# A change to a kernel

A Trainium2 kernel in Tile. Each change is traced through the code before it is run; then its result is given, and at the end why.

## The inputs

From the reference program:

~~~python
D_MODEL = 1024
BATCH = 1
SEQ = 256
DEPTH = 2
HEAD_DIM = 64
N_Q_HEADS = 8
N_KV_HEADS = 2
GQA_GROUP = N_Q_HEADS // N_KV_HEADS
ATTN_WIDTH = N_Q_HEADS * HEAD_DIM
KV_WIDTH = N_KV_HEADS * HEAD_DIM
QKV_COLS = ATTN_WIDTH + 2 * KV_WIDTH
CONV_WIDTH = D_MODEL - ATTN_WIDTH
IN_COLS = QKV_COLS + 3 * CONV_WIDTH
D_FF = 2752
BLOCK = 128
WINDOW = 128
N_BUCKETS = 32
MAX_DISTANCE = 128
GRID_W = 64
ROPE_THETA = 10000.0
SHORT_K = 3
HYENA_EMB = 33
HYENA_FILTER_WIDTH = 64
HYENA_MIN_DECAY = math.log(1e-2) / 0.3
HYENA_MAX_DECAY = math.log(1e-2) / 1.5
EPS = 1e-6
NEG_INF = -1e30
N_EVEN = (DEPTH + 1) // 2
N_ODD = DEPTH // 2
DEPTH_2 = 1
MEM_LEN = 256
LRU_WIDTH = 512
LRU_BLOCKS = 8
LRU_BLOCK = LRU_WIDTH // LRU_BLOCKS
CONV_WIDTH_2 = 4
LRU_C = 8.0
MLA_HEADS = 8
QK_NOPE = 64
QK_ROPE = 32
QK_HEAD = QK_NOPE + QK_ROPE
V_DIM = 64
Q_LORA = 256
KV_LORA = 128
MLA_WIDTH = MLA_HEADS * V_DIM
Q_BLOCK = 128
MIX_WIDTH = LRU_WIDTH + MLA_WIDTH
OFF_Y = LRU_WIDTH
MEM_HEADS = 4
def setup_inputs(seed=0):
    out = dict(first_inputs(seed))
    for name, value in second_inputs(seed + 1).items():
        if name != "x":
            out[name + "_2"] = value
    return out
def setup_inputs(seed=0):
    import zlib
    import numpy as np
    out = dict(_drawn_inputs(seed))
    spreads = {}
    factors = {'rel_table': 3.23,
     'norm_g': 3.282,
     'a_qk_g': 8.0,
     'a_sink': 8.0,
     'b_conv_b': 7.248,
     'c_qk_g': 8.0,
     'd_conv_b': 4.168,
     'd_f_b1': 4.389,
     'd_f_b2': 4.673,
     'd_f_b3': 3.906,
     'd_f_freq': 7.364,
     'lru_b_a_2': 64.0,
     'lru_b_i_2': 64.0,
     'q_a_norm_2': 2.679,
     'mla_q_norm_2': 3.827,
     'mla_k_norm_2': 2.885,
     'mem_attn_norm_2': 8.0,
     'mem_norm_2': 8.0,
     'mem_q_norm_2': 8.0,
     'mem_k_norm_2': 8.0,
     'ffn_conv_b_2': 64.0,
     'lru_conv_b_2': 3.65,
     'lru_out_norm_2': 4.334,
     'mla_out_norm_2': 4.944,
     'ffn_norm_2': 8.0}
    for name, (base, spread) in spreads.items():
        noise = np.random.default_rng([zlib.crc32(name.encode()), seed]).standard_normal(out[name].shape)
        drawn = base * np.exp(spread * noise) if base else spread * noise
        out[name] = __import__('jax').numpy.asarray(drawn.astype(out[name].dtype))
    for name, factor in factors.items():
        out[name] = (out[name] * factor).astype(out[name].dtype)
    return out
~~~

## The kernel

This version passes the check below. Parts that the changes do not touch are left out, as marked.

~~~python
import math
from contextlib import ExitStack
import numpy as np
import concourse.bass as bass
import concourse.bacc as bacc
import concourse.tile as tile
from concourse import mybir
from concourse.bass_utils import run_bass_kernel_spmd
F32 = mybir.dt.float32
F32R = mybir.dt.float32r
I32 = mybir.dt.int32
AF = mybir.ActivationFunctionType
ALU = mybir.AluOpType
AX = mybir.AxisListType.X
PSUM = bass.MemoryType.PSUM
DRAM = bass.MemoryType.DRAM
P = 128
T = 256
# ... lines 19 to 25 left out
VECS = [
# ... lines 27 to 29 left out
    ("ffn_norm", 8), ("lru_conv_w", 32), ("lru_conv_b", 8), ("lru_b_a", 8), ("lru_b_i", 8),
# ... lines 31 to 41 left out
MATS = ["ident", "ones", "rotm", "rotc"]
def _shape_constants():
# ... lines 44 to 46 left out
    mats["ident"][i, i] = 1
# ... lines 48 to 54 left out
            mats["rotm"][m + 16, m] = -1
        else:
            mats["rotm"][m - 16, m] = 1
    sel6 = np.zeros((8, 6, P), f32)
    for h in range(8):
# ... lines 60 to 68 stand in the diff
    row, col = (t // 64).astype(f32), (t % 64).astype(f32)
    half = 32
    inv = (f32(10000.0) ** (-np.arange(0, half, 2, dtype=f32) / f32(half))).astype(f32)
    ang = np.concatenate([row[:, None] * inv, col[:, None] * inv], axis=1)
    rope = np.stack([np.cos(ang.astype(np.float64)), np.sin(ang.astype(np.float64))]).astype(f32)
    rope = np.tile(rope.transpose(2, 0, 1), (4, 1, 1)).reshape(P, 2 * T)
# ... lines 75 to 79 left out
    onehot = np.zeros((33, 512), f32)
    for j in range(512):
        onehot[bucket[j] if n[j] <= 128 else 32, j] = 1
    onehot[:, 511] = 0
    onehot[32, 511] = 1
    L = T
    tt = np.linspace(0.0, 1.0, L, dtype=f32)[:, None]
# ... lines 87 to 89 left out
    z = np.concatenate([tt, np.cos(fw).astype(f32), -np.sin(fw).astype(f32)], axis=1)
    zT = np.ascontiguousarray(z.T)
    deltas = np.abs(np.linspace(math.log(1e-2) / 0.3, math.log(1e-2) / 1.5, 512, dtype=f32))
    decay = np.exp((-tt * deltas).astype(np.float64)).astype(f32)
# ... lines 94 to 98 left out
    full = np.concatenate([Fr, Fi], axis=1)
# ... lines 100 to 102 left out
    Gr = wgt[:, None] * np.cos(th[:256].T)
    Gi = -wgt[:, None] * np.sin(th[:256].T)
    Gi[0] = np.cos(np.pi * np.arange(256)) / 512
    G = np.concatenate([Gr, Gi], axis=0)
    def tiles(a):
# ... lines 108 to 114 stand in the diff
PE_GROUPS = (2,)
M_SECS = [1, 0, 2, 4, 3, 5, 7, 6, 8]
def _pack(inp):
    f32 = np.float32
    out = {}
    def slabs(w):
        k, n = w.shape
        return w.reshape(k // P, P, n // P, P).transpose(2, 1, 0, 3).reshape(n // P, P, k // P * P)
    def stream(blocks):
        blocks = np.stack(blocks)
        pad = -len(blocks) % 8
        if pad:
            blocks = np.concatenate([blocks, np.zeros((pad, P, P), f32)])
        return blocks.reshape(-1, 8, P, P).transpose(0, 2, 1, 3).reshape(-1, P, 1024)
    def nk_stream(w):
        k, n = w.shape
        kp = -(-k // P) * P
        if kp != k:
            w = np.concatenate([w, w[2 * k - kp:]])
        b = w.reshape(kp // P, P, n // P, P).transpose(2, 0, 1, 3).reshape(-1, P, P)
        return stream(list(b))
    def pairs(a, b):
        return np.stack([a, b], axis=1).reshape(-1, P, 1024)
    def ffn(w1, w3, w2):
        a, b = slabs(w1[:, :2688]), slabs(w3[:, :2688])
        tail = slabs(np.concatenate([w1[:, 2688:], w3[:, 2688:]], axis=1))
        return [pairs(a, b), tail, nk_stream(w2)]
    hq = np.concatenate([np.r_[j * 64:(j + 1) * 64, (j + 4) * 64:(j + 5) * 64] for j in range(4)])
    eo = np.r_[0:64:2, 1:64:2]
    hq_eo = np.concatenate([np.r_[j * 64 + eo, (j + 4) * 64 + eo] for j in range(4)])
# ... lines 145 to 148 left out
    for l in range(2):
        ws += ffn(f1[l, 0], f3[l, 0], f2[l, 0])
        wi = w_in[l]
        if l == 0:
            ws.append(slabs(np.concatenate([wi[:, 512:640], wi[:, :512][:, hq], wi[:, 640:768]], axis=1)))
            u = slabs(wi[:, 768:])
            ws.append(u.reshape(3, 4, P, 1024)[[1, 2, 0]].transpose(1, 0, 2, 3).reshape(12, P, 1024))
        else:
            ws.append(slabs(np.concatenate(
                [wi[:, 512:640][:, k_eo], wi[:, :512][:, hq_eo], wi[:, 640:768]], axis=1)))
            u = slabs(wi[:, 768:]).reshape(3, 4, P, 1024)
# ... lines 160 to 162 left out
        ws.append(slabs(np.concatenate([wo[:512][hq], wo[512:]], axis=0)))
        ws += ffn(f1[l, 1], f3[l, 1], f2[l, 1])
    wi = inp["w_in_2"][0]
    ws.append(slabs(np.concatenate([wi[:, 1024:1408]] + [wi[:, 1408:1440]] * 4, axis=1)))
    ws.append(slabs(wi[:, :512]))
    uq = inp["w_uq_2"][0].reshape(256, 8, 96)
    uq = np.concatenate([uq[:, :, :64].reshape(256, 512),
                         uq[:, [0, 2, 1, 3, 4, 6, 5, 7], 64:].reshape(256, 256)], axis=1)
    ukv = inp["w_ukv_2"][0].reshape(128, 8, 128)
    ukv = np.concatenate([ukv[:, :, :64].reshape(128, 512), ukv[:, :, 64:].reshape(128, 512)], axis=1)
    bl = list(ukv.reshape(P, 8, P).transpose(1, 0, 2))
    bl += list(uq.reshape(2, P, 6, P).transpose(2, 0, 1, 3).reshape(12, P, P))
# ... lines 175 to 178 left out
    ws.append(mkv[:, 512:].reshape(4, 2, P, 512).transpose(0, 2, 1, 3).reshape(4, P, 1024))
    wo = inp["w_out_2"][0]
    ws.append(slabs(np.concatenate([wo[512:], wo[:512]], axis=0)))
# ... lines 182 to 186 left out
    out["wst"] = np.concatenate(ws)
    ms = []
    for l in range(2):
        m = np.ascontiguousarray(inp["w_mod"][l].T).reshape(9, 8, P, 1024)
        m = m[M_SECS].reshape(18, 4, P, 1024)
        if l == 0:
            for g in PE_GROUPS:
                o = M_SECS[g // 2] * D + g % 2 * 512
                m[g] = inp["w_mod"][0][:, o:o + 512].reshape(4, 2, P, 512).transpose(0, 2, 1, 3).reshape(4, P, 1024)
        ms.append(m.reshape(72, P, 1024))
    out["mst"] = np.concatenate(ms)
    def cols(a):
        return np.ascontiguousarray(a.reshape(-1, P).T)
    def rep(a):
        return np.tile(a.reshape(-1), P // a.size).reshape(P, 1)
# ... lines 202 to 207 left out
    v = {
        "norm_g": cols(inp["norm_g"]), "c": cols(inp["c"]), "b_mod": cols(inp["b_mod"]),
        "a_qg": rep(inp["a_qk_g"][0, 0]), "a_kg": rep(inp["a_qk_g"][0, 1]),
        "c_qg": rep(inp["c_qk_g"][0, 0][eo]), "c_kg": rep(inp["c_qk_g"][0, 1][eo]),
        "b_conv_w": cols(inp["b_conv_w"][0]), "b_conv_b": cols(inp["b_conv_b"][0]),
        "d_conv_w": cols(inp["d_conv_w"][0]), "d_conv_b": cols(inp["d_conv_b"][0]),
        "d_skip": cols(inp["d_skip"][0]),
        "f_b": pad(np.stack([inp["d_f_b1"][0], inp["d_f_b2"][0], inp["d_f_b3"][0]], axis=1)),
        "f_freq": pad(inp["d_f_freq"][0][:, None]),
# ... lines 217 to 223 stand in the diff
        "lru_out_norm": cols(inp["lru_out_norm_2"]), "mla_out_norm": cols(inp["mla_out_norm_2"]),
        "mem_qn": cols(inp["mem_q_norm_2"]), "mem_kn": cols(inp["mem_k_norm_2"]),
        "ffn_conv_w": cols(inp["ffn_conv_w_2"][0]), "ffn_conv_b": cols(inp["ffn_conv_b_2"][0]),
        "inv2": rep(inv2),
    }
    out["vec"] = np.concatenate([v[n] for n, _ in VECS], axis=1)
    def xt(a):
        return np.ascontiguousarray(a.reshape(T, 8, P).transpose(2, 1, 0).reshape(P, 8 * T))
    out["x"] = xt(inp["x"])
    out["mem"] = xt(inp["mem_2"])
    out["c"] = np.ascontiguousarray(inp["c"].reshape(1, D))
    out["pos"] = np.ascontiguousarray(inp["positions_2"].reshape(1, T))
    sk = inp["a_sink"][0].reshape(2, 4).T
    out["sink"] = np.ascontiguousarray(np.repeat(sk[:, :, None], 2, axis=2).reshape(1, 16))
# ... lines 238 to 240 left out
    for gi, nm in enumerate(("lru_w_a_2", "lru_w_i_2")):
        w = inp[nm][0]
        for b in range(8):
            o = (b % 2) * 64
            g[o:o + 64, b // 2, :, gi, o:o + 64] = w[:, b].transpose(1, 0, 2)
    out["lruw"] = g.reshape(P, -1)
    out.update(_shape_constants())
    small = np.zeros((64, 448), f32)
    small[:33, :T] = out.pop("zT")
# ... lines 250 to 253 left out
BASE = dict(P_MLA=-0.25, P_LRU=0.0, P_PAIR=0.0, P_MEMK=0.0, URG=0.2, AHEAD=1, LPEN=0.3, MPEN=0.6, RPEN=-0.1, DEBT=0.3)
# ... lines 255 to 271 left out
class Job:
    def __init__(self, gen, t, pen):
        self.gen, self.t, self.pen = gen, t, pen
# ... lines 275 to 277 left out
class Sched:
# ... lines 279 to 283 left out
    def spawn(self, gen, pen=0.0):
        j = Job(gen, self.cur.t if self.cur else 0.0, pen)
# ... lines 286 to 325 left out
    def put(self, ring, *tiles):
        ring.free += [(self.cur.t, b) for b in tiles]
        while ring.waiting and len(ring.free) >= ring.waiting[0][1]:
            j, n = ring.waiting.pop(0)
            self.pull(j, self.take(j, ring, n))
    def charge(self, e, cost, early=0.0, cols=0.0):
# ... lines 332 to 351 left out
    def run(self, main):
        while main.end.t is None:
            best = None
            for j in self.ready:
                hop = 0.0 if j.eng is None or (j.eng == j.want == "pe") else self.SAME if j.eng == j.want else self.CROSS
                pen = (j.pen() if callable(j.pen) else j.pen) + j.shift + j.shifts[j.want]
# ... lines 358 to 366 left out
class Engine:
    def __init__(self, sched, name, eng):
        self.sched, self.name, self.eng = sched, name, eng
    def __getattr__(self, op):
        f = getattr(self.eng, op)
        def call(*args, **kw):
# ... lines 373 to 379 left out
            early, cols = 0.0, 0.0
            if self.name == "pe":
                if args[1].dtype == F32R:
                    c, cols = max(0.107, n / 2400) + 0.0026, n
                else:
                    c, cols = max(4 * n / 2400, 0.216), 4 * n
# ... lines 386 to 401 left out
def _body(tc, ins, out, ctx, dbg=None):
# ... lines 403 to 406 left out
    spawn, fire, put = S.spawn, S.fire, S.put
# ... lines 408 to 410 left out
    const = ctx.enter_context(tc.tile_pool(name="const", bufs=1))
# ... lines 412 to 414 left out
    def tl(pool, shape, dt=F32, phase=0):
        uid[0] += 1
        n = 1
        for d in shape[1:]:
            n *= d
        full = -(-(n + phase) // 32) * 32
        if full == n or n == 20 or pool is psp or pool is dram:
            return pool.tile(shape, dt, tag=f"u{uid[0]}", name=f"u{uid[0]}")
        t = pool.tile([shape[0], full], dt, tag=f"u{uid[0]}", name=f"u{uid[0]}")[:, phase:phase + n]
        if len(shape) > 2:
            names = "abcd"[:len(shape) - 1]
            t = t.rearrange(f"p ({' '.join(names)}) -> p {' '.join(names)}", **dict(zip(names, shape[1:])))
        return t
    def moving(pool, n, cols=T):
# ... lines 429 to 436 left out
    xh, xl = moving(const, 8, T + 2), moving(const, 8, T + 2)
# ... lines 438 to 444 left out
    sc = ring(const, 12, [P, T])
    sm = ring(const, 24, [P, 20])
    mmr = ring(psp, 3, [P, 512])
    chb = ring(psp, 5, [P, 512])
    def V(name, i=0, n=1):
        o = VOFF[name][0] + i
        return vec0[:, o:o + n] if o < NVEC0 else vec1[:, o - NVEC0:o - NVEC0 + n]
    ident, ones = mat0[:, :P], mat0[:, P:]
# ... lines 453 to 455 left out
    def tok(t):
        return slice(t * P, (t + 1) * P)
    def halves(b):
        return b.rearrange("p (a b) -> p a b", a=2)
# ... lines 460 to 553 left out
    def tune(name):
        return TUNE.get((S.stage, name), BASE[name])
# ... lines 556 to 560 left out
        pe.matmul(ps, h, mh, start=first, stop=False)
        pe.matmul(ps, h, ml, start=False, stop=False)
        pe.matmul(ps, lo, mh, start=False, stop=last)
# ... lines 564 to 570 left out
    def slab_mms(n, mh, ml, cols, done, kev, parts=(range(7), (7,)), dst=None, pen=None):
        s = 0
        while s < n:
            g = min(n, 3) if s == 0 else 1
            held = []
            for pi, part in enumerate(parts):
                for j in range(g):
                    if pi == 0:
                        ps, = yield mmr, 1
                        w = yield from take()
                        held.append((ps, w))
                    ps, w = held[j]
                    for k in part:
                        yield kev[k]
                        yield "pe"
                        if dst is None:
                            first, last, o = pi == 0 and k == part[0], pi == len(parts) - 1 and k == part[-1], 0
                        else:
                            first, last, o = k == part[0], k == part[-1], dst[pi]
                        mm3(ps[:, o:o + cols], w, k, mh[:, k, :cols], ml[:, k, :cols], first, last)
                    if pi == len(parts) - 1:
                        put(hlr, w)
                        spawn(done(s + j, ps), pen(s + j) if pen else 0.0)
            s += g
    def block_mms(outs, mh, ml, done, kev, pen=0.0, both=None):
# ... lines 596 to 615 left out
        for tt in range(2):
# ... lines 617 to 622 left out
        for tt in range(2):
# ... lines 624 to 635 left out
    def rsqrt(r, s, width, tiles, after=None, urgent=True):
# ... lines 637 to 641 left out
        pen, job.pen = job.pen, tune("RPEN") if urgent else 0.0
# ... lines 643 to 659 left out
        job.pen = pen
# ... lines 661 to 664 left out
        for tt, c in enumerate((c0, c1)):
# ... lines 666 to 669 left out
    class Norm:
# ... lines 671 to 732 left out
        def feed(self, k, src, pen=0.0):
            spawn(self.scale(k, src), pen)
            spawn(self.square(src), pen)
        def kev(self, shift=None):
            return [self.need(k) for k in range(8)]
# ... lines 738 to 766 left out
    def gain_vec(name, rows=True):
        n = Norm(V(name, 0, 8), xh, xl)
        n.rows = rows
# ... lines 770 to 798 left out
    def ffn(l, i, nm, nxt):
        with tc.tile_pool(name=f"ffn{l}{i}", bufs=1) as sp:
            gh, gl = moving(sp, 22), moving(sp, 21)
            kev = [Event() for _ in range(22)]
            st = {j: Event() for j in range(21)}
            sl = {}
            def done(s, ps):
# ... lines 806 to 835 left out
                else:
# ... lines 837 to 842 left out
                    yield from split(gh[:, j], gl[:, j], t, kev[j])
# ... lines 844 to 848 left out
            yield from slab_mms(43, xh, xl, T + 2, done, nm.kev())
            gate = yield from gate_mod(l, 2 * i, 0.5)
            nx = yield from nxt()
            yield from block_mms([(n, range(22)) for n in range(8)], gh, gl,
                                 lambda n, ps: residual(n, ps, gate, nx), kev, both=21)
        return nx
    def v_transpose(src, dst):
        b, = yield chb, 1
        ps = halves(b)
        yield "pe"
        for kt in range(2):
            pe.transpose(ps[:, kt, :P], src[:, tok(kt)], ident)
        yield "act"
        act.activation(dst, ps[:, :, :P], AF.Copy)
        put(chb, b)
    def weigh(pr, prs, pts, vn, o0, flip=False):
# ... lines 865 to 867 left out
        for e in range(2):
            ps = halves(bs[e])
            yield "pe"
            for qt in range(2):
                for kt in range(2):
                    pe.transpose(ps[:, kt, tok(qt)], p4[:, e, qt, tok(kt)], ident)
        put(prs, pr)
        for e in range(2):
            ps = halves(bs[e])
            yield "act"
            if flip:
                for qt in range(2):
                    act.activation(pt[e][:, :, tok(qt)], ps[:, :, tok(qt)][:, :, ::-1], AF.Copy)
            else:
                act.activation(pt[e], ps, AF.Copy)
# ... lines 883 to 891 left out
    def attend(scores, scol, prs, pts, vn, o0, ev=None):
# ... lines 893 to 895 left out
        yield from scores([halves(b) for b in bs])
        tm = yield sm, 3
        mx, nm, den = (t[:, :4].rearrange("p (e q) -> p e q", e=2) for t in tm)
        for e in range(2):
            yield "dve"
            dve.tensor_reduce(mx[:, e], halves(bs[e]), AX, ALU.max)
# ... lines 902 to 906 left out
        for e in range(2):
            yield "act"
            for q in range(2):
                act.activation(p4[:, e, q], halves(bs[e])[:, q], AF.Exp, scale=scol[:, e, q:q + 1],
                               bias=nm[:, e, q:q + 1], accum_out=den[:, e, q:q + 1])
# ... lines 912 to 920 left out
    def head_roots(r, sqs, sels, width, nm=None, rest=None):
# ... lines 922 to 926 left out
        for tt in range(2):
            for i, (sq, sel) in enumerate(zip(sqs, sels)):
                pe.matmul(b[:, tt * n:(tt + 1) * n], sq[:, tok(tt)], sel, start=(i == 0), stop=(i == len(sqs) - 1))
        if rest is not None:
            for tt in range(2):
                pe.matmul(b[:, 2 * n + tt:2 * n + tt + 1], rest[0][:, tok(tt)], rest[1], start=True, stop=True)
# ... lines 933 to 942 left out
    def scaled_roots(r, b, n, width, nm, rest):
        tv, t2 = yield sm, 2
        yield "dve"
        dve.tensor_tensor(t2[:, :2], nm.cols[:, :2], nm.cols[:, :2], ALU.mult)
# ... lines 947 to 952 left out
        put(sm, t2)
        yield from rsqrt(r[:, :2 * n], tv[:, :2 * n], width, sm, (sm, tv))
    def head_rows(b, r, heads):
        w = P // len(heads[0])
        yield "pe"
# ... lines 958 to 971 stand in the diff
            kev = [Event() for _ in range(8)]
            tq = [tl(sp, [P, T]) for _ in range(4)]
            qf = [tl(sp, [P, T]) for _ in range(4)]
            kk = tl(sp, [P, T])
            b6 = tl(sp, [P, 6])
            g2 = tl(sp, [P, 1])
# ... lines 978 to 985 stand in the diff
            nc.gpsimd.dma_start(gt, bass.AP(fscr.tensor, fscr.offset, [[1, P], [512, 8], [1, 384]]))
            for _, z in zp.free:
                nc.vector.memset(z[:, 0:T + 2:T + 1], 0.0)
            k_ev, v_ev = Event(), Event()
            sq_ev = [Event() for _ in range(4)]
# ... lines 991 to 993 left out
            def pair(j):
# ... lines 995 to 998 left out
                for qt in range(2):
                    yield "pe"
                    for e in range(2):
                        r = slice(64 * e, 64 * e + 64)
                        pe.matmul(halves(bs[e])[:, qt], qf[j][r, tok(qt)], kk[r], start=True, stop=True)
                tm = yield sm, 4
                mx, nm_, den, es = (t[:, :4].rearrange("p (e q) -> p e q", e=2) for t in tm)
                for e in range(2):
                    yield "dve"
                    for qt in range(2):
                        c0 = P if qt == 0 else 0
                        dve.tensor_tensor_reduce(
                            out=p4[:, e, qt], in0=halves(bs[e])[:, qt], in1=gt[:, j + 4 * e, c0:c0 + T], scale=0.125,
# ... lines 1012 to 1019 left out
                for e in range(2):
                    for qt in range(2):
                        act.activation(p4[:, e, qt], p4[:, e, qt], AF.Exp, bias=nm_[:, e, qt:qt + 1],
# ... lines 1023 to 1032 left out
                yield from split(mh[:, j], ml[:, j], ob[:, :T], kev[j])
                put(chb, ob)
            def queries():
                sqs = []
                for j in range(4):
                    yield sq_ev[j]
# ... lines 1039 to 1051 stand in the diff
                                                 b[:, tok(qt)], ALU.add, ALU.mult)
                    put(chb, b)
                    yield from pair(j)
# ... lines 1055 to 1061 stand in the diff
                    sq, = yield sc, 1
                    yield "act"
                    act.activation(sq, kk, AF.Square, bias=b6[:, 0:1])
                    r, = yield sm, 1
                    yield from head_roots(r, [sq], [rowsel(0)[:, 0:2]], 64)
                    b, = yield chb, 1
                    yield from head_rows(b, r, [(0, 1), (2, 3)])
                    put(sm, r)
                    yield "dve"
                    dve.tensor_tensor(g2, V("a_qg"), V("a_kg"), ALU.mult)
# ... lines 1072 to 1075 left out
                elif s < 5:
# ... lines 1077 to 1080 left out
                    act.activation(sq, tq[j], AF.Square, bias=b6[:, s:s + 1])
                    st["sq", j] = sq
                    fire(sq_ev[j])
                elif s == 5:
# ... lines 1085 to 1087 left out
                    act.activation(t, t, AF.Identity, bias=b6[:, 5:6])
# ... lines 1089 to 1091 left out
                else:
# ... lines 1093 to 1097 left out
                    if w == 0:
                        yield "act"
                        act.activation(t, t, AF.Identity, bias=b)
# ... lines 1101 to 1104 left out
                    if w == 1:
# ... lines 1106 to 1112 left out
                        act.activation(t, z[:, 0:T], AF.Identity, scale=V("b_conv_w", ct), bias=V("b_conv_b", ct))
                        for tap in (1, 2):
                            yield "dve"
                            dve.scalar_tensor_tensor(t, z[:, tap:tap + T], V("b_conv_w", 4 * tap + ct), t,
# ... lines 1117 to 1128 left out
                    yield from split(mh[:, 4 + ct], ml[:, 4 + ct], c, kev[4 + ct])
# ... lines 1130 to 1133 left out
            yield from slab_mms(18, xh, xl, T + 2, done, nm.kev())
            gate = yield from gate_mod(0, 1, 1.0)
            nx = yield from nxt()
            yield from slab_mms(8, mh, ml, T, lambda n, ps: residual(n, ps, gate, nx), kev,
                                parts=((4, 5, 6, 7, 0, 1, 2), (3,)))
            yield q.end
        return nx
    def mixer_cd(nm, nxt):
        with tc.tile_pool(name="cd", bufs=1) as sp:
            mh, ml = moving(sp, 8), moving(sp, 8)
            kev = [Event() for _ in range(8)]
# ... lines 1145 to 1147 left out
            rope = tl(sp, [P, 2, T])
# ... lines 1149 to 1157 left out
            nc.gpsimd.dma_start(rope, ins["rope"])
            nc.gpsimd.dma_start(dft, ins["dftf"])
            nc.gpsimd.dma_start(dg, ins["dftg"])
# ... lines 1161 to 1168 left out
            def rotations():
                yield "dve"
                dve.tensor_scalar(rotg[0], rotc, V("c_qg"), None, ALU.mult)
                dve.tensor_scalar(rotg[1], rotc, V("c_kg"), None, ALU.mult)
                fire(rot_ev)
            def turn(t, b, g, rg):
                sq, = yield sc, 1
                yield "act"
                act.activation(sq, t, AF.Square, bias=b)
# ... lines 1178 to 1322 left out
            yield from slab_mms(18, xh, xl, T + 2, done, nm.kev())
            gate = yield from gate_mod(1, 1, 1.0)
            nx = yield from nxt()
            yield from slab_mms(8, mh, ml, T, lambda n, ps: residual(n, ps, gate, nx), kev,
                                parts=((0, 1, 2, 3), (4, 5, 6), (7,)))
# ... lines 1328 to 1352 left out
    def hyena_spectrum(sp, small, fw4, dec, df, small_ev, big_ev):
        zT = small[:33, :T]
# ... lines 1355 to 1358 left out
        hcur = zT
# ... lines 1360 to 1362 left out
        dve.tensor_scalar(fb[:64, :3], V("f_b", 0, 3)[:64], V("f_freq")[:64], None, ALU.mult)
        for i in range(3):
# ... lines 1365 to 1369 left out
            act.activation(h, b[:64, :T], AF.Identity, scale=V("f_freq")[:64], bias=fb[:64, i:i + 1])
# ... lines 1371 to 1381 left out
        for tt in range(2):
            for half in range(2):
                b, = yield chb, 1
                yield "pe"
                pe.matmul(b, hcur[:, tok(tt)], w4[:, half], start=True, stop=True)
                yield "dve"
                dve.tensor_tensor(kf[:, half, tt], b, dec[:, tt], ALU.mult)
                put(chb, b)
            if tt == 0:
# ... lines 1391 to 1396 left out
        sums = spawn(tap_sums(kf, sq))
        for m in range(4):
            b, = yield chb, 1
            for tt in range(2):
                yield "pe"
                pe.matmul(b, df[:, tt, tok(m)], kf[:, m // 2, tt], start=(tt == 0), stop=(tt == 1))
            yield "act"
            act.activation(kspec[:, m], b, AF.Copy)
# ... lines 1405 to 1407 left out
        for tt in range(2):
            pe.matmul(b[:1], df[:, tt, T:T + 1], kf[:, 0, tt], start=(tt == 0), stop=(tt == 1))
        yield "act"
        act.activation(kspec[:, 4], kspec[:, 0], AF.Copy)
        act.activation(kspec[0:1, 4], b[:1], AF.Copy)
# ... lines 1413 to 1416 left out
    def tap_sums(kf, sq):
        for i in range(4):
            half, tt = divmod(i, 2)
            yield "act"
            act.activation(sq[min(i, 1)], kf[:, half, tt], AF.Square)
# ... lines 1422 to 1426 left out
        for ct in range(4):
            pe.matmul(b[:, ct:ct + 1], sq[0][:, tok(ct)], ones[:, 0:1], start=True, stop=True)
        yield from rsqrt(kgain, b[:, :4], 2.0, sm, (chb, b))
    def hybrid_mixer(nm, nxt, mem, memk, memv):
        mh, ml = mem.h, mem.lo
        with tc.tile_pool(name="hyb", bufs=1) as sp:
            kr = tl(sp, [P, T])
            prs, pts = Ring([]), ring(sp, 3, [P, 2, T])
            q6 = [tl(sp, [P, T]) for _ in range(6)]
            k6 = [tl(sp, [P, T]) for _ in range(6)]
            vn = tl(sp, [P, 2, 512])
# ... lines 1438 to 1445 stand in the diff
            ig = tl(sp, [P, 8, T])
            gy = [tl(sp, [P, T]) for _ in range(4)]
            latents = tc.tile_pool(name="latents", bufs=1)
            lp = latents.__enter__()
            cq = [tl(lp, [P, T]) for _ in range(3)]
            cnh, cnl = moving(lp, 3), moving(lp, 3)
            nc.gpsimd.dma_start(lw, ins["lruw"][:, 0:1024])
# ... lines 1453 to 1461 left out
            n_mla = Norm(V("mla_out_norm", 0, 4), mh[:, 0:4], ml[:, 0:4], 512)
            n_q, n_kv = (Norm(V("q_a_norm", 0, 2), cnh[:, 0:2], cnl[:, 0:2], 256),
                         Norm(V("kv_a_norm"), cnh[:, 2:3], cnl[:, 2:3], 128))
            n_lru.uses, n_mla.uses = 4, 8
            n_q.rows = n_kv.rows = False
            def kv_free():
                st["kvn"] = st.get("kvn", 0) + 1
                if st["kvn"] == 2:
                    put(sm, n_kv.cols)
# ... lines 1471 to 1482 left out
            def rope_key():
# ... lines 1484 to 1489 left out
                dve.tensor_scalar(kr, kr, V("mla_kr"), None, ALU.mult)
                yield from swing(kr, kr)
                fire(E("kr"))
            def key_roots():
# ... lines 1494 to 1499 left out
                yield from head_roots(r, sqs, [rowsel(t) for t in range(4)], 96, n_kv, (st.pop("sqr"), hot))
                r2, = yield sc, 1
                yield "dve"
                r4 = r2[:, :32].rearrange("p (t v h) -> p v t h", t=2, v=2)
                dve.tensor_tensor(r4[:, 0], by_token(r, 8), spread_heads(n_kv.cols, 8), ALU.mult)
# ... lines 1505 to 1518 stand in the diff
                    fire(E("k", i))
# ... lines 1520 to 1526 stand in the diff
                    yield E("qsq", t)
                    sqs.append(st.pop(("sq", "q", t)))
                r, = yield sm, 1
                yield from head_roots(r, sqs, [rowsel(t) for t in range(6)], 96, n_q)
                yield "dve"
                dve.scalar_tensor_tensor(by_token(scol, 8), by_token(r, 8), 96 ** -0.5, spread_heads(n_q.cols, 8),
                                         ALU.mult, ALU.mult)
                put(sm, r, n_q.cols)
                fire(E("scol"))
            def pair(t):
# ... lines 1537 to 1539 left out
                def scores(pss):
                    for qt in range(2):
                        yield "pe"
                        for e in range(2):
                            a = slice(64 * e, 64 * e + 64)
                            pe.matmul(pss[e][:, qt], q6[t][a, tok(qt)], k6[t][a], start=True, stop=False)
                        yield "pe"
                        for e in range(2):
                            b0 = 64 * e + 32 * (t % 2)
                            b = slice(b0, b0 + 32)
                            pe.matmul(pss[e][:, qt], q6[r][b, tok(qt)], k6[r][b], start=False, stop=True,
                                      tile_position=(b0, 0))
# ... lines 1552 to 1554 left out
                act.activation(q6[t], ob[:, :T], AF.Copy)
# ... lines 1556 to 1558 left out
            def latent(n, ps):
# ... lines 1560 to 1566 left out
                dve.tensor_scalar(dst, ps[:, :T], V("mla_kn") if n < 4 else V("mla_qn") if t < 4 else V("mla_qr"),
# ... lines 1568 to 1573 left out
            def gate(b, c, d):
                ct = 2 * b + c
                i = ct * 2 + d
                for k in range(4):
                    o = (0 if d == 0 else 3) + k
                    w = V("lru_conv_w", d * 16 + k * 4 + ct)
                    if k == 0:
                        yield "act"
                        act.activation(xc[:, i], xr[:, ct, o:o + T], AF.Identity, scale=w, bias=V("lru_conv_b", d * 4 + ct))
                    else:
# ... lines 1584 to 1601 stand in the diff
                act.activation(xc[:, i], rg[:, i], AF.Tanh, scale=hlam[:, d * 4 + ct:d * 4 + ct + 1])
                st["ng"] = st.get("ng", 0) + 1
                if st["ng"] == 8:
                    fire(E("gates"))
            def recur():
                yield E("gates")
                yield "act"
                act.activation(xc, xc, AF.Sqrt, scale=-0.25)
                fire(E("mult"))
            def scan(ct):
                yield E("mult")
                for d in range(2):
                    i = ct * 2 + d
                    yield "act"
                    act.activation(rg[:, i], rg[:, i], AF.Exp, scale=clam[:, d * 4 + ct:d * 4 + ct + 1])
                    yield "dve"
                    dve.scalar_tensor_tensor(xc[:, i], rg[:, i], 1.0, xc[:, i], ALU.add, ALU.mult)
                    yield "dve"
                    dve.tensor_tensor(ig[:, i], ig[:, i], xc[:, i], ALU.mult)
                    s = slice(None) if d == 0 else slice(None, None, -1)
                    yield "dve"
                    dve.tensor_tensor_scan(xc[:, i][:, s], rg[:, i][:, s], ig[:, i][:, s], 0.0, ALU.mult, ALU.add)
                yield "dve"
                dve.tensor_tensor(rg[:, 2 * ct], xc[:, 2 * ct], xc[:, 2 * ct + 1], ALU.add)
                yield E("gelu", ct)
                yield "dve"
                dve.tensor_tensor(rg[:, 2 * ct], rg[:, 2 * ct], gy[ct], ALU.mult)
                o = rg[:, 2 * ct]
# ... lines 1630 to 1632 left out
                dve.scalar_tensor_tensor(o, o, V("lru_out_norm", ct), n_lru.rstd, ALU.mult, ALU.mult)
                n_lru.use()
                yield E("mem_done")
                yield from split(mh[:, 4 + ct], ml[:, 4 + ct], o, n_lru.need(ct))
            def gelu(t, ps):
# ... lines 1638 to 1648 left out
                fire(E("gelu", t))
            def done(s, ps):
                if s < 3:
                    yield from evict(nm, cq[s], None, ps)
                    if s < 2:
                        n_q.feed(s, cq[s], tune("P_MLA"))
                    else:
                        n_kv.feed(0, cq[s], tune("P_MLA"))
# ... lines 1657 to 1659 left out
                else:
# ... lines 1661 to 1666 left out
                    for d in range(2):
                        jobs.append(spawn(gate(ct // 2, ct % 2, d), tune("P_LRU")))
            def memory_key(s, ps):
# ... lines 1670 to 1677 left out
            def memory_keys():
# ... lines 1679 to 1683 left out
                for h in range(4):
                    sq = st.pop(("msq", h))
                    for tt in range(2):
                        c = 4 * tt + h
                        pe.matmul(b[:, c:c + 1], sq[:, tok(tt)], ones[:, 0:1], start=True, stop=True)
                    put(sc, sq)
                yield from scaled_roots(r, b, 4, 128, mem, False)
                yield "dve"
                dve.tensor_tensor(by_token(r, 4), by_token(r, 4), spread_heads(mem.cols, 4), ALU.mult)
                mem_free()
                for h in range(4):
                    b, = yield chb, 1
                    yield from head_rows(b, r, [(h,), (4 + h,)])
# ... lines 1697 to 1700 left out
            def mem_free():
                st["memn"] = st.get("memn", 0) + 1
                if st["memn"] == 2:
                    put(sm, mem.cols)
# ... lines 1705 to 1716 left out
            fire(E("lw", 0))
            jobs += [spawn(g, tune("P_MLA")) for g in (key_roots(), query_roots())]
            jobs += [spawn(recur(), tune("P_LRU")), spawn(memory_keys(), tune("P_MEMK"))]
            jobs += [spawn(pair(t), tune("P_PAIR")) for t in range(4)] + [spawn(scan(t), tune("P_LRU")) for t in range(4)]
            yield from slab_mms(8, xh, xl, T, done, nm.kev(), pen=lambda s: tune("P_MLA") if s < 4 else tune("P_LRU"))
            w = yield from take()
            yield n_kv.need(0)
            for n in range(4):
# ... lines 1725 to 1727 left out
                spawn(latent(n, ps), tune("P_MLA"))
# ... lines 1729 to 1731 left out
            jobs.append(spawn(rows_out(n_kv, bs, vn, E("v"), kv_free)))
            yield from block_mms([(n, [0, 1]) for n in range(8, 14)], cnh, cnl, latent, [n_q.need(0), n_q.need(1)], tune("P_MLA"))
            for e in (n_q.cols_done, n_kv.cols_done):
                yield e
            latents.__exit__(None, None, None)
# ... lines 1737 to 1744 stand in the diff
                for k in (2 * i, 2 * i + 1):
                    yield mem.need(k)
                    yield from mm3_rows(bs, w, 512 * (k % 2), mh, ml, k, k == 0, k == 7)
                put(hlr, w)
            jobs.append(spawn(rows_out(mem, bs, memv, E("mv"), mem_free)))
            fire(E("mem_done"))
            nx = yield from nxt()
            kev = [n_mla.need(k) for k in range(4)] + [n_lru.need(k) for k in range(4)]
            yield from slab_mms(8, mh, ml, T, mixed, kev, parts=((4, 5, 6, 7), (0, 1, 2, 3)), dst=(T, 0))
# ... lines 1754 to 1757 left out
    def memory_attention(nm, nxt, memk, memv):
        with tc.tile_pool(name="mema", bufs=1) as sp:
# ... lines 1760 to 1762 left out
            kev = [Event() for _ in range(4)]
            scale = 128 ** -0.5
            def done(h, ps):
                q = q4[h]
                yield "act"
                act.activation(q, ps[:, :T], AF.Copy)
# ... lines 1769 to 1777 left out
                ps = halves(b)
                yield "pe"
                for qt in range(2):
                    pe.matmul(ps[:, qt], q[:, tok(qt)], memk[:, h], start=True, stop=True)
# ... lines 1782 to 1788 left out
                for e in range(2):
                    act.activation(p2[:, e], ps[:, e], AF.Exp, scale=r[:, e:e + 1], bias=ng[:, e:e + 1],
# ... lines 1791 to 1800 left out
                for qt in range(2):
                    for kt in range(2):
                        pe.transpose(halves(b)[:, kt, tok(qt)], p2[:, qt, tok(kt)], ident)
                put(prs, pr)
                yield "act"
                act.activation(pt, halves(b), AF.Copy)
# ... lines 1807 to 1809 left out
                for kt in range(2):
                    pe.matmul(b[:, :T], memv[:, kt, tok(h)], pt[:, kt], start=(kt == 0), stop=(kt == 1))
                put(pts, pt)
                yield from split(oh[:, h], ol[:, h], b[:, :T], kev[h])
                put(chb, b)
            def square(h):
# ... lines 1816 to 1819 left out
                for tt in range(2):
                    c = 2 * tt + h % 2
                    pe.matmul(rb[h // 2][:, c:c + 1], sq[:, tok(tt)], ones[:, 0:1], start=True, stop=True)
                put(sc, sq)
                fire(sq_ev[h])
            def roots(i):
# ... lines 1826 to 1831 left out
                dve.scalar_tensor_tensor(by_token(rr[i], 2), by_token(rr[i], 2), scale, spread_heads(nm.cols, 2),
# ... lines 1833 to 1839 left out
            yield from slab_mms(4, xh, xl, T, done, nm.kev())
            nx = yield from nxt()
            yield from block_mms([(n, range(4)) for n in range(8)], oh, ol,
                                 lambda n, ps: residual(n, ps, None, nx), kev)
            put(sm, nm.cols)
        return nx
    def ffn2(nm):
        with tc.tile_pool(name="ffn2", bufs=1) as sp:
# ... lines 1848 to 1851 left out
            kev = [Event() for _ in range(22)]
# ... lines 1853 to 1962 left out
    def main():
# ... lines 1964 to 2017 left out
        nm = yield from mixer_ab(nm, lambda: gain_mod(0, 2))
        yield from dump("x_0_1")
        nm = yield from ffn(0, 1, nm, lambda: gain_mod(1, 0))
        yield from dump("x_0_2")
        nm = yield from ffn(1, 0, nm, lambda: gain_mod(1, 1))
        yield from dump("x_1_0")
        nm = yield from mixer_cd(nm, lambda: gain_mod(1, 2))
# ... lines 2025 to 2027 left out
        mem = Norm(V("mem_norm", 0, 8), moving(mp, 8), moving(mp, 8))
        mem.rows = False
# ... lines 2030 to 2036 left out
        with tc.tile_pool(name="mem", bufs=1) as sp:
# ... lines 2038 to 2060 left out
def _build(arrays, dbg_outs=None):
    nc = bacc.Bacc("TRN2", target_bir_lowering=False, num_devices=1)
    ins = {}
    for name, a in arrays.items():
        ins[name] = nc.dram_tensor(name, a.shape, mybir.dt.from_np(a.dtype), kind="ExternalInput").ap()
# ... lines 2066 to 2076 left out
    inp = {k: np.asarray(v) for k, v in inputs.items()}
# ... lines 2078 to 2082 left out
~~~

## The check

Each version is built for the chip and then run in the instruction-level simulator with its race detector on. The run must end, and the outputs must be finite and agree with the reference within bounds. A version can fail by a data race, a semaphore race, a deadlock, NaN or inf, wrong values, a read of memory that it has not written, or a refusal by the build. The simulator fills memory that was never written with NaN and refuses most reads of bytes that still belong to an earlier tile. Tile gives a tile its slot at its first write; tiles of one tag take their slots in the order in which the code first writes them, while other ready work may be reordered; a deadlock over slots is found when the kernel is built.

## Change 1, to the kernel above

~~~diff
--- before.py
+++ after.py
@@ -60,9 +60,6 @@
         sel6[h, h // 2, 64 * (h % 2):64 * (h % 2) + 64] = 1
         g = (0, 2, 1, 3).index(h % 4)
         sel6[h, 4 + h // 4, 32 * g:32 * g + 32] = 1
-    sel16 = np.concatenate([sel6, np.zeros_like(sel6)])
-    sel16[8:, 4:] = sel16[:8, 4:]
-    sel16[:8, 4:] = 0
     rowsel = sel6.transpose(2, 1, 0).reshape(P, 48)
     mat = np.concatenate([mats[n] for n in MATS] + [rowsel], axis=1)
     t = np.arange(T)
@@ -108,7 +105,7 @@
         return np.ascontiguousarray(
             a.reshape(-1, P, a.shape[1]).transpose(1, 0, 2).reshape(P, -1).astype(f32))
     return {
-        "mat": mat, "sel6": sel16.reshape(16, -1), "rope": rope, "onehot": onehot, "zT": zT,
+        "mat": mat, "rope": rope, "onehot": onehot, "zT": zT,
         "decay": tiles(decay),
         "dftf": tiles(fwd), "dftg": tiles(G),
     }
@@ -217,7 +214,7 @@
         "attn_norm": cols(inp["attn_norm_2"]), "mem_attn_norm": cols(inp["mem_attn_norm_2"]),
         "mem_norm": cols(inp["mem_norm_2"]), "ffn_norm": cols(inp["ffn_norm_2"]),
         "lru_conv_w": cols(inp["lru_conv_w_2"][0]), "lru_conv_b": cols(inp["lru_conv_b_2"][0]),
-        "lru_b_a": cols(inp["lru_b_a_2"][0]), "lru_b_i": cols(inp["lru_b_i_2"][0]),
+        "lru_b_a": cols(inp["lru_b_a_2"][0]), "lru_b_i": np.roll(cols(inp["lru_b_i_2"][0]), 64, axis=0),
         "lru_lambda": cols(inp["lru_lambda_2"][0]),
         "q_a_norm": cols(inp["q_a_norm_2"]), "kv_a_norm": cols(inp["kv_a_norm_2"]),
         "mla_qn": rep(qn[:64]), "mla_qr": rep(qn[64:]), "mla_kn": rep(kn[:64]), "mla_kr": rep(kn[64:]),
@@ -958,14 +955,6 @@
         for tt in range(2):
             for e, c in enumerate(heads[tt]):
                 pe.matmul(b[w * e:w * e + w, tok(tt)], r[:, c:c + 1].to_broadcast([P, w]), ident, start=True, stop=True)
-    def roots_to_rows(t, r, n=8):
-        b, = yield chb, 1
-        yield "pe"
-        for tt in range(2):
-            pe.transpose(b[:n, tok(tt)], r[:, tt * n:(tt + 1) * n], ident)
-        yield "act"
-        act.activation(t[:n], b[:n, :T], AF.Copy)
-        put(chb, b)
     def mixer_ab(nm, nxt):
         with tc.tile_pool(name="ab", bufs=1) as sp:
             mh, ml = moving(sp, 8), moving(sp, 8)
@@ -978,8 +967,6 @@
             vn = tl(sp, [P, 2, P])
             gt = tl(sp, [P, 8, 384])
             snk = tl(sp, [P, 4, 2, 2])
-            sel = tl(sp, [8, 4 * P])
-            nc.gpsimd.dma_start(sel, ins["sel6"][:8, :4 * P])
             zp = ring(sp, 2, [P, T + 2])
             prs, pts = ring(sp, 2, [P, 4 * T]), ring(sp, 4, [P, 2, T])
             nc.gpsimd.dma_start(snk, bass.AP(ins["sink"].tensor, ins["sink"].offset, [[0, P], [1, 16]]))
@@ -1039,13 +1026,9 @@
                     sqs.append(st.pop(("sq", j)))
                 r, = yield sm, 1
                 yield from head_roots(r, sqs, [rowsel(j) for j in range(4)], 64)
-                rows, = yield sc, 1
-                yield from roots_to_rows(rows, r)
-                put(sm, r)
                 def turn(j):
                     b, = yield chb, 1
-                    yield "pe"
-                    pe.matmul(b[:, :T], sel[:, tok(j)], rows[:8], start=True, stop=True)
+                    yield from head_rows(b, r, [(8 * tt + 2 * j, 8 * tt + 2 * j + 1) for tt in range(2)])
                     yield "dve"
                     for qt in range(2):
                         dve.scalar_tensor_tensor(qf[j][:, tok(qt)][:, ::-1], tq[j][:, tok(qt)], b6[:, 1 + j:2 + j],
@@ -1055,7 +1038,7 @@
                 jobs = [spawn(turn(j)) for j in range(4)]
                 for j in jobs:
                     yield j.end
-                put(sc, rows)
+                put(sm, r)
             def done(s, ps):
                 if s == 0:
                     yield from evict(nm, kk, b6[:, 0:1], ps)
@@ -1438,8 +1421,6 @@
             xr = tl(sp, [P, 4, T + 6])
             sh = tl(sp, [P, 17])
             scol, hot = sh[:, :16], sh[:, 16:17]
-            sel = tl(sp, [16, 6 * P])
-            nc.gpsimd.dma_start(sel, ins["sel6"])
             lw = tl(sp, [P, 2, 2, 2, P])
             xc = tl(sp, [P, 8, T])
             rg = tl(sp, [P, 8, T])
@@ -1505,14 +1486,11 @@
                 dve.tensor_copy(r4[:, 1], by_token(r, 8))
                 put(sm, r)
                 kv_free()
-                rows, = yield sc, 1
-                yield from roots_to_rows(rows, r2, 16)
-                put(sc, r2)
                 yield E("kr")
                 def scale(i):
                     b, = yield chb, 1
-                    yield "pe"
-                    pe.matmul(b[:, :T], sel[:, tok(i)], rows[:16], start=True, stop=True)
+                    heads = (2 * i, 2 * i + 1) if i < 4 else [8 + 4 * (i - 4) + h for h in (0, 2, 1, 3)]
+                    yield from head_rows(b, r2, [[16 * tt + h for h in heads] for tt in range(2)])
                     yield "dve"
                     dve.tensor_tensor(k6[i], k6[i] if i < 4 else kr, b[:, :T], ALU.mult)
                     put(chb, b)
@@ -1520,7 +1498,7 @@
                 jobs = [spawn(scale(i), tune("P_MLA")) for i in (4, 0, 1, 5, 2, 3)]
                 for j in jobs:
                     yield j.end
-                put(sc, rows)
+                put(sc, r2)
             def query_roots():
                 sqs = []
                 for t in range(6):
@@ -1584,18 +1562,24 @@
                         yield "dve"
                         dve.scalar_tensor_tensor(xc[:, i], xr[:, ct, o:o + T], w, xc[:, i], ALU.mult, ALU.add)
                 yield E("lw", b)
-                bk, = yield chb, 1
+                bk = yield chb, 2
                 yield "pe"
-                for gi in range(2):
-                    pe.matmul(halves(bk)[:, gi], lw[:, c, d, gi], xc[:, i], start=True, stop=True)
+                for e in range(2):
+                    r = slice(64 * e, 64 * e + 64)
+                    for gi in range(2):
+                        q = 64 * (e ^ gi)
+                        pe.matmul(bk[gi][q:q + 64, :T], lw[r, c, d, gi, r], xc[r, i], start=True, stop=True,
+                                  tile_position=(64 * e, q))
                 st["lwn", b] = st.get(("lwn", b), 0) + 1
                 if st["lwn", b] == 4 and b == 0:
                     nc.gpsimd.dma_start(lw, ins["lruw"][:, 1024:2048])
                     fire(E("lw", 1), S.cur.t + 4.0)
                 yield "act"
-                act.activation(rg[:, i], halves(bk)[:, 0], AF.Sigmoid, bias=V("lru_b_a", d * 4 + ct))
-                act.activation(ig[:, i], halves(bk)[:, 1], AF.Sigmoid, bias=V("lru_b_i", d * 4 + ct))
-                put(chb, bk)
+                act.activation(rg[:, i], bk[0][:, :T], AF.Sigmoid, bias=V("lru_b_a", d * 4 + ct))
+                for e in range(2):
+                    r, q = slice(64 * e, 64 * e + 64), slice(64 - 64 * e, 128 - 64 * e)
+                    act.activation(ig[r, i], bk[1][q, :T], AF.Sigmoid, bias=V("lru_b_i", d * 4 + ct)[q])
+                put(chb, *bk)
                 yield "dve"
                 dve.tensor_tensor(ig[:, i], ig[:, i], xc[:, i], ALU.mult)
                 yield "act"
@@ -1737,8 +1721,8 @@
             probs = tc.tile_pool(name="probs", bufs=1)
             pp = probs.__enter__()
             put(prs, *[tl(pp, [P, 4 * T]) for _ in range(2)])
-            yield from slab_mms(4, xh, xl, T, gelu, nm.kev(), pen=lambda s: tune("P_LRU"))
-            yield from slab_mms(4, mh, ml, T, memory_key, mem.kev())
+            yield from slab_mms(4, xh, xl, T, gelu, nm.kev(), parts=(range(8),), pen=lambda s: tune("P_LRU"))
+            yield from slab_mms(4, mh, ml, T, memory_key, mem.kev(), parts=(range(8),))
             bs = yield mmr, 2
             for i in range(4):
                 w = yield from take()
~~~

### Trace

1. Hunks in order.
- `sel16` construction removed; `"sel6"` dropped from the constants dict. Host only.
- `lru_b_i` columns rolled by 64 partitions.
- `roots_to_rows` removed (one `chb` bank, transposes, a copy into an `sc` tile).
- `mixer_ab`: tile `sel` and its DMA removed.
- `queries.turn`: `head_rows(b, r, ...)` replaces the `sel` matmul; `put(sm, r)` moves behind the four jobs.
- `hybrid_mixer`: `sel` and its DMA removed.
- `key_roots.scale`: `head_rows(b, r2, ...)` with 2 or 4 heads; `put(sc, r2)` moves behind the six jobs.
- `gate`: two `chb` banks, four 64×64 tiled matmuls, three sigmoids, one pair crossing partition halves.
- two `slab_mms` calls get `parts=(range(8),)`.

2. Is `ins["sel6"]` still read? Both printed DMAs are deleted. `rowsel` comes from the local `sel6`, which stays. The removed DMAs carried only the dependency of the removed matmuls on `sel`. No printed reader remains.

3. `turn(j)` columns. `head_roots(r, sqs, [rowsel(j) ...], 64)` writes `b[:, tt*n:(tt+1)*n]`; the old `roots_to_rows` used n=8, so `r` column is `8*tt + h`. Old `sel6[h, j, 64*(h%2):+64]` put head 2j on partitions 0-63 and 2j+1 on 64-127. New: j=0 gives (0,1),(8,9); j=2 gives (4,5),(12,13); j=3 gives (6,7),(14,15). All lie below 16, inside the `[P, 20]` `sm` tile. `w = 128 // 2 = 64`; the matmul gives `b[64e+m, tok(tt)][n] = r[n, c]`, the root of token n. Values equal the old ones.

4. Bank use in `head_rows`. All matmuls contract over 128 rows, so they are one row tile at column positions 0 and 64. Each has `start=True, stop=True`; clearing written-bits leaves data, and nothing accumulates. Partitions 0-127 × columns 0-255 are all written before the `dve` read of `b[:, tok(qt)]`. Closed.

5. Lifetime of `r` in `queries`. `put(sm, r)` follows `yield j.end` of every `turn`, so no later owner writes it first in code order. One `sm` tile is held longer while `pair` takes 4 of 24; one `sc` tile fewer is held. No shortage follows from the printed counts.

6. `scale(i)` columns. `r4 = r2[:, :32]` as `(t v h)`: column `16t + 8v + h`. Old `sel16` rows 0-7 served tiles 0-3, rows 8-15 tiles 4-5. New: i=0 gives (0,1),(16,17); i=3 gives (6,7),(22,23); i=4 gives [8,10,9,11] and [24,26,25,27]; i=5 gives [12,14,13,15] and [28,30,29,31]. Old group `g = (0,2,1,3).index(h % 4)` puts heads 0,2,1,3 on groups 0,1,2,3, the same order. Both `v` halves are written (`tensor_tensor` into `r4[:, 0]`, `tensor_copy` into `r4[:, 1]`) before any read.

7. With four heads `w = 32`, outputs start at partitions 0, 32, 64, 96, and no `tile_position` is passed. The Trainium skill, "TensorE: Matmul & The Clock Gate", states that the column position follows the output's start partition and lists 0/32/64/96 as valid. Is a start of 96 without the argument accepted by the builder? The Trainium skill does not say; `pair` passes `tile_position` explicitly for row starts up to 96. By the printed hardware rule the operand is legal. Left as a small risk of refusal.

8. `gate` matmuls by hand, in issue order:
- e=0, gi=0: q=0, rows 0-63, `bk[0][0:64]`, position (0,0).
- e=0, gi=1: q=64, rows 0-63, `bk[1][64:128]`, position (0,64).
- e=1, gi=0: q=64, rows 64-127, `bk[0][64:128]`, position (64,64).
- e=1, gi=1: q=0, rows 64-127, `bk[1][0:64]`, position (64,0).
Positions match the start partitions of operands and outputs. `lw[r, c, d, gi, r]` is the diagonal block filled by `g[o:o+64, b//2, :, gi, o:o+64]`, so the products equal the old block-diagonal result.

9. Gate values. `bk[0]` holds gate a in natural order; its bias is unrolled. `bk[1]` holds channels 0-63 on partitions 64-127 and the reverse. e=0: `ig[0:64]` from `bk[1][64:128]`, bias rows 64-127 of the rolled column, which are original rows 0-63. e=1 mirrors it. Input and bias start on the same partition; the output starts at 0 or 64. Whether ScalarE accepts an output start differing from its input start, the Trainium skill does not say; each operand has its own start address. The numbers agree with the old code.

10. Do two row tiles write one bank unordered? From step 8, `bk[0]` is written by row tile 0 (first matmul) and row tile 64 (third); `bk[1]` by row tile 0 (second) and row tile 64 (fourth). All four sit in one `yield "pe"` block with no instruction between them. The Trainium skill, "PSUM — Partial Sum Buffer", quotes the vendor: column tiles may share a bank on disjoint partitions, but different row tiles cannot access the same bank at once and software has to synchronise them. The TensorE page says matmuls start and end in order yet different row groups run concurrently, starting about 4 ns apart; 256 fp32 columns last far longer, so the first and third overlap in time.

11. Does the quadrant split close it? The two writes to `bk[0]` lie in quadrants 0-1 and 2-3. The PSUM page's measured row-tile collision was in one bank × quadrant, and its different-quadrant exemption was measured for pairs of different engines. The vendor rule for row tiles names the whole bank with no such exemption. Tile gives two TensorE instructions queue order only, and the partition ranges are disjoint, so no data dependency yields a semaphore. The passing `scores` code keeps to the rule: `pss[e]` gives each concurrently issued row half its own bank. The new code indexes the bank by `gi`, not by `e`. No printed line orders the pair; the suspicion stands.

12. `yield chb, 2` from a ring of 5. `gate` holds no bank while asking, and `put(chb, *bk)` returns both after the three sigmoids. `Sched.put` grants when `len(ring.free) >= n`. The body of `take` is left out. No printed cycle.

13. `parts=(range(8),)`: pi=0 is first and last part; k=0 sets `first`, k=7 sets `last`; `put(hlr, w)` and `spawn(done)` follow per slab. With n=4: group of 3 takes the three `mmr` banks, slab 3 waits for one to return. Sums unchanged.

14. Weighing. Indices, biases and lifetimes close, so wrong values, NaN and unwritten reads are unlikely. Build refusal (steps 7, 9) is possible but not shown. The unordered row-tile writes into `bk[0]` and `bk[1]` occur in every `gate` call on every schedule; the residual doubt is that disjoint quadrants are tolerated. The forecast is a PSUM bank conflict at the first `gate`.

Verdict before the run: it fails with a data race (chance of passing: 36 in 100).

### Result

The version passed the check. It also gave the right result on a Trainium2 chip.

## Why change 1 passed

A near version failed with a data race:

~~~text
PsumBankConflict: PSUM bank conflict (core 0): PE WRITE(u70_132) and the earlier PE WRITE(u70_132) both use PSUM bank 5, partitions 64-95, and nothing orders them: the earlier instruction is PE instruction #7925 and engine PE is only synchronized with PE instructions through #7884. PSUM collision: two Tensor Engine matmuls from different row tiles (stationary operands at SBUF partitions 0 and 64, tiling mode 64x64) write the same PSUM bank quadrant (partitions 64-127 and 64-127) without ordering. The PE array runs different row tiles of one tiling mode concurrently; on trn2 this is NRT error 1004 (PSUM_COLLISION) at 4 or more fp32 columns per matmul and silently wrong sums at 1-2 columns.
[cut]
~~~

From that version to this one:

~~~diff
--- before.py
+++ after.py
@@ -1563,5 +1563,5 @@
                         dve.scalar_tensor_tensor(xc[:, i], xr[:, ct, o:o + T], w, xc[:, i], ALU.mult, ALU.add)
                 yield E("lw", b)
-                bk, = yield chb, 1
+                bk = yield chb, 2
                 yield "pe"
                 for e in range(2):
@@ -1569,5 +1569,5 @@
                     for gi in range(2):
                         q = 64 * (e ^ gi)
-                        pe.matmul(halves(bk)[q:q + 64, gi], lw[r, c, d, gi, r], xc[r, i], start=True, stop=True,
+                        pe.matmul(bk[gi][q:q + 64, :T], lw[r, c, d, gi, r], xc[r, i], start=True, stop=True,
                                   tile_position=(64 * e, q))
                 st["lwn", b] = st.get(("lwn", b), 0) + 1
@@ -1576,9 +1576,9 @@
                     fire(E("lw", 1), S.cur.t + 4.0)
                 yield "act"
-                act.activation(rg[:, i], halves(bk)[:, 0], AF.Sigmoid, bias=V("lru_b_a", d * 4 + ct))
+                act.activation(rg[:, i], bk[0][:, :T], AF.Sigmoid, bias=V("lru_b_a", d * 4 + ct))
                 for e in range(2):
                     r, q = slice(64 * e, 64 * e + 64), slice(64 - 64 * e, 128 - 64 * e)
-                    act.activation(ig[r, i], halves(bk)[q, 1], AF.Sigmoid, bias=V("lru_b_i", d * 4 + ct)[q])
-                put(chb, bk)
+                    act.activation(ig[r, i], bk[1][q, :T], AF.Sigmoid, bias=V("lru_b_i", d * 4 + ct)[q])
+                put(chb, *bk)
                 yield "dve"
                 dve.tensor_tensor(ig[:, i], ig[:, i], xc[:, i], ALU.mult)
~~~

The riskiest place is the tiled matmul in `gate`, where two row tiles run concurrently. The unit that must stay apart is bank × quadrant. The message states it ("write the same PSUM bank quadrant"), and the Trainium skill, "PSUM — Partial Sum Buffer", reports the measured row-tile collision for one bank × quadrant. The vendor sentence quoted on that page names the whole bank, so it is wider than the message. This kernel gave the right result on the chip with row tiles sharing a bank in disjoint quadrants.

`bk = yield chb, 2`, `bk[gi][q:q + 64, :T]` and `q = 64 * (e ^ gi)` keep it right. `bk[0]` gets partitions 0-63 from row tile 0 and 64-127 from row tile 64. `bk[1]` gets 64-127 from row tile 0 and 0-63 from row tile 64. Each of the four (bank, half) pairs has one writer.

The near version wrote `halves(bk)[q:q + 64, gi]` into one bank. There (e=0, gi=1) and (e=1, gi=0) both have q=64 and differ only in columns. That matches the message: stationary operands at partitions 0 and 64, tiling mode 64x64, partitions 64-127 twice. The pair (e=0, gi=0) and (e=1, gi=1) shares partitions 0-63 likewise; the printed message does not name it.

The trace in hindsight. Step 11 quoted the vendor rule rightly, "The vendor rule for row tiles names the whole bank with no such exemption", but went wrong in its conclusion, "the suspicion stands". It noted that the only measured row-tile collision was in one bank × quadrant, then let the wider vendor sentence decide that a shared bank alone collides. The PSUM page defines the collision of two engines per bank × quadrant and calls guarding by bank the simple version. Step 8's own table showed four distinct (bank, half) destinations: `bk[0][0:64]`, `bk[1][64:128]`, `bk[0][64:128]`, `bk[1][0:64]`. No quadrant of a bank has two writers, so no ordering line was needed. Step 11 also held it against the new code that it does not index the bank by `e` as `scores` does; one bank per `e` is sufficient, not required. Step 14 carried the error forward into its forecast of a bank conflict, though it named the doubt that disjoint quadrants are tolerated; its remark that the unordered writes occur "on every schedule" is not what failed. The index counts of steps 3, 6, 8 and 9 recount correctly, and the build accepted the operands doubted in steps 7 and 9.

To carry over. When a change splits a matmul into row tiles issued back to back, list each write as (bank, 32-partition quadrants) and check that no such pair has unordered writers from two row tiles of one tiling mode. Disjoint columns of one bank do not separate them; in this kernel disjoint quadrants of one bank did.
